# A change to a kernel

A Trainium2 kernel in Tile. Each change is traced through the code before it is run; then its result is given, and at the end why.

## The inputs

From the reference program:

~~~python
D_MODEL = 1024
BATCH = 1
SEQ = 512
DEPTH = 2
N_MIXERS = 3
N_SSD_LAYERS = (DEPTH + 2) // N_MIXERS
N_S5_LAYERS = (DEPTH + 1) // N_MIXERS
N_DSA_LAYERS = DEPTH // N_MIXERS
NORM_EPS = 1e-6
FFN_DIM = 2816
SSD_INNER = 2 * D_MODEL
SSD_HEAD_DIM = 64
SSD_HEADS = SSD_INNER // SSD_HEAD_DIM
SSD_GROUPS = 8
SSD_HEADS_PER_GROUP = SSD_HEADS // SSD_GROUPS
SSD_STATE = 128
SSD_CONV = 4
SSD_CONV_DIM = SSD_INNER + 2 * SSD_GROUPS * SSD_STATE
SSD_PROJ = SSD_INNER + SSD_CONV_DIM + SSD_HEADS
SCAN_CHUNK_MAX = 256
S5_GROUP_WIDTH = 16
S5_GROUPS = D_MODEL // S5_GROUP_WIDTH
S5_STATE = 64
ATTN_HEADS = 16
ATTN_HEAD_DIM = D_MODEL // ATTN_HEADS
IDX_HEADS = 8
IDX_DIM = 64
TOPK_MAX = 256
QUERY_BLOCK = 128
ROPE_THETA = 10000.0
DSA_Q = ATTN_HEADS * ATTN_HEAD_DIM
DSA_PROJ = DSA_SPLITS[-1] + IDX_HEADS
kernel_name = "hybrid_ssd_s5_dsa_macaron"
~~~

The reference program's inputs, by name, type and shape:

~~~text
x: float32 [1, 512, 1024]
ffn1_norm: float32 [2, 1024]
ffn1_w_in: float32 [2, 1024, 5632]
ffn1_w_out: float32 [2, 2816, 1024]
mix_norm: float32 [2, 1024]
ffn2_norm: float32 [2, 1024]
ffn2_w_in: float32 [2, 1024, 5632]
ffn2_w_out: float32 [2, 2816, 1024]
ssd_in_proj: float32 [1, 1024, 6176]
ssd_conv_w: float32 [1, 4, 4096]
ssd_conv_b: float32 [1, 4096]
ssd_dt_bias: float32 [1, 32]
ssd_a_log: float32 [1, 32]
ssd_d: float32 [1, 32]
ssd_gate_norm: float32 [1, 2048]
ssd_out_proj: float32 [1, 2048, 1024]
s5_b_re: float32 [1, 64, 64, 16]
s5_b_im: float32 [1, 64, 64, 16]
s5_c_re: float32 [1, 64, 16, 64]
s5_c_im: float32 [1, 64, 16, 64]
s5_lam_re: float32 [1, 64, 64]
s5_lam_im: float32 [1, 64, 64]
s5_log_step: float32 [1, 64]
s5_d: float32 [1, 1024]
s5_glu_w: float32 [1, 1024, 2048]
s5_glu_b: float32 [1, 2048]
dsa_in_proj: float32 [0, 1024, 1736]
dsa_out_proj: float32 [0, 1024, 1024]
final_norm: float32 [1024]
~~~

## The kernel

This version passes the check below. Parts that the changes do not touch are left out, as marked.

~~~python
import math
from contextlib import ExitStack
import concourse.bass as bass
import concourse.tile as tile
from concourse import mybir
from concourse.masks import make_identity
from concourse._compat import with_exitstack
F32 = mybir.dt.float32
F32R = mybir.dt.float32r
I32 = mybir.dt.int32
AF = mybir.ActivationFunctionType
OP = mybir.AluOpType
AX = mybir.AxisListType
T = 512
D = 1024
KD = 8
FF = 2816
FT = 22
PARTS = ((0, 8), (8, 15), (15, 22))
NG = 8
EPS = 1e-6
MAGIC = 12582912.0
MAN = {mybir.EngineType.PE}
STAGES = ["f1_0", "ssd", "f2_0", "f1_1", "s5", "f2_1"]
@with_exitstack
def trunk_kernel(ctx, tc, x, ffn1_norm, ffn1_w_in, ffn1_w_out, mix_norm, ffn2_norm, ffn2_w_in, ffn2_w_out,
# ... lines 27 to 30 left out
    V, S, G, PE = nc.vector, nc.scalar, nc.gpsimd, nc.tensor
    const = ctx.enter_context(tc.tile_pool(name="const", bufs=1))
    wpool = ctx.enter_context(tc.tile_pool(name="wpool", bufs=3))
    hpool = ctx.enter_context(tc.tile_pool(name="hpool", bufs=8))
    work = ctx.enter_context(tc.tile_pool(name="work", bufs=2))
    psum = ctx.enter_context(tc.tile_pool(name="psum", bufs=4, space=bass.MemoryType.PSUM))
    dram = ctx.enter_context(tc.tile_pool(name="dram", bufs=1, space=bass.MemoryType.DRAM))
    def mm_ps():
        return psum.tile([128, 512], F32, tag="mm", name="mm", bufs=4)
    def aux_ps():
        return psum.tile([128, 512], F32, tag="aux", name="aux", bufs=4)
    def paced(dst, src):
        tc.keep_in_program_order(nc.sync.dma_start(dst, src))
    def rows_ap(src, r0, n, w=128):
        return bass.AP(tensor=src.tensor, offset=src.offset + r0 * w, ap=[[w, n], [1, w]])
    ident = const.tile([128, 128], F32, name="ident")
    make_identity(nc, ident)
    ones = const.tile([128, 128], F32, name="ones")
    V.memset(ones, 1.0)
    kmask = const.tile([128, 16], F32, name="kmask")
    qres = const.tile([128, 8], F32, name="qres")
    qsel = const.tile([128, 128], F32, name="qsel")
    def masks():
        V.tensor_reduce(kmask, ident.rearrange("p (k q) -> p k q", q=8), axis=AX.X, op=OP.add)
        V.tensor_reduce(qres, ident.rearrange("p (k q) -> p q k", q=8), axis=AX.X, op=OP.add)
        V.tensor_copy(qsel.rearrange("p (c q) -> p c q", q=8), qres[:, None, :].to_broadcast([128, 16, 8]))
    xT = [const.tile([128, T], F32, name=f"xT{d}") for d in range(KD)]
    pre_es, xin_es = ExitStack(), ExitStack()
    pre = pre_es.enter_context(tc.tile_pool(name="pre0", bufs=2))
    xin = xin_es.enter_context(tc.tile_pool(name="xin", bufs=1))
    xt4 = xin.tile([128, 4, D], F32, name="xt4")
    def x_in(j, eng):
        js = slice(j * 256, j * 256 + 256)
        tc.keep_in_program_order(eng.dma_start(xt4[:, :, js], x[0].rearrange("(t p) d -> p t d", p=128)[:, :, js]))
    vrow = [xin.tile([n, 128], F32, name=f"vrow{i}") for i, n in enumerate((104, 128, 18, 16))]
    cols = [const.tile([128, v.shape[0]], F32, name=f"cols{i}") for i, v in enumerate(vrow)]
    C = {"f1": (3, 0), "cw": (1, 0), "sd": (2, 0), "dtb": (2, 16), "al": (2, 17)}
    def cols_of(i):
        n = vrow[i].shape[0]
        p = aux_ps()
        PE.transpose(p[:, :n], vrow[i], ident[0:n, 0:n])
        V.tensor_copy(cols[i], p[:, :n])
    tc.keep_in_program_order(nc.scalar.dma_start(vrow[3], rows_ap(ffn1_norm, 0, 16)))
    x_in(0, nc.sync)
    warm = const.tile([128, 1], F32, name="warm")
    r = 0
    for nm, src, n in (("mix", mix_norm, 16), ("f2", ffn2_norm, 16), ("fin", final_norm, 8),
                       ("gn", ssd_gate_norm, 16), ("cb", ssd_conv_b, 32), ("gb", s5_glu_b, 16)):
# ... lines 79 to 82 left out
    sdr = xin.tile([16, 2], F32, name="sdr")
    G.dma_start(sdr, rows_ap(ssd_d, 0, 16, 2))
    for i, src in enumerate((ssd_dt_bias, ssd_a_log)):
        G.dma_start(vrow[2][16 + i:17 + i].rearrange("a (q h) -> a q h", q=4),
                    bass.AP(tensor=src.tensor, offset=src.offset, ap=[[32, 1], [0, 4], [1, 32]]))
    def late_cols():
        V.tensor_copy(vrow[2][0:16].rearrange("a (h p) -> a h p", p=64), sdr[:, :, None].to_broadcast([16, 2, 64]))
        for i in range(3):
            cols_of(i)
    def col(nm, j=0, n=1):
        i, r0 = C[nm]
        return cols[i][:, r0 + j:r0 + j + n]
    def both(*fs):
        return lambda: [f() for f in fs]
    def newton_rsqrt(ps4, n, scale):
        v = work.tile([128, 16], F32, name="nw_v")[:, :n]
        hv = work.tile([128, 16], F32, name="nw_h")[:, :n]
        y = work.tile([128, 16], F32, name="nw_y")[:, :n]
        a = work.tile([128, 16], F32, name="nw_a")[:, :n]
        V.tensor_scalar(v, ps4, scale, EPS, op0=OP.mult, op1=OP.add)
        V.tensor_scalar(hv, v, -0.5, None, op0=OP.mult)
        V.tensor_scalar(a.bitcast(I32), v.bitcast(I32), 1, None, op0=OP.logical_shift_right)
        V.tensor_scalar(y.bitcast(I32), a.bitcast(I32), -1, 0x5f3759df, op0=OP.mult, op1=OP.add)
        for _ in range(3):
# ... lines 107 to 109 left out
        return y
    def compact_sum(accs, p=None, first=True, last=True):
        p = p or aux_ps()
        for i, acc in enumerate(accs):
            for c in range(4):
                for q in range(4):
                    PE.matmul(p[q * 32:(q + 1) * 32, c:c + 1], acc[:, c * 128 + q * 32:c * 128 + q * 32 + 32],
                              ones[:, 0:1], start=first and i == 0 and c == 0, stop=last and i == len(accs) - 1,
                              skip_group_check=True)
        return p
    def bcast_rows(y4):
        p = aux_ps()
        for c in range(4):
            PE.transpose(p[:, c * 128:(c + 1) * 128], y4[:, c:c + 1].to_broadcast([128, 128]), ident)
        return p
    class Prep:
        def __init__(self, kind, gain, sink=None):
            self.kind, self.gain, self.sink = kind, gain, sink
            self.H, self.L = [None] * KD, [None] * KD
            self.acc = None
            self.later = []
        def square(self, d):
            sq = work.tile([128, T], F32, name="sq")
            S.activation(sq, xT[d], AF.Square)
            if d == 0:
                self.acc = work.tile([128, T], F32, name="acc", bufs=1)
                V.tensor_copy(self.acc, sq)
            elif d < KD - 1:
                V.tensor_tensor(self.acc, self.acc, sq, op=OP.add)
            else:
                self.sq = sq
        def take(self, d):
            g = col(self.gain[0], self.gain[1] + d)
            if self.kind == "hilo":
                h = hpool.tile([128, T], F32R, name="hH")
                S.activation(h, xT[d], AF.Copy, scale=g)
                lo = hpool.tile([128, T], F32R, name="hL")
                V.scalar_tensor_tensor(lo, xT[d], g, h.bitcast(F32), op0=OP.mult, op1=OP.subtract)
                self.H[d], self.L[d] = h, lo
                self.square(d)
            else:
                self.square(d)
                self.later.append(self.sink(d, g))
        def sums(self):
            self.ps = compact_sum([self.acc, self.sq])
        def flush(self):
            while self.later:
                self.later.pop(0)()
        def finish(self):
            self.y4 = newton_rsqrt(self.ps[:, 0:4], 4, 1.0 / D)
            if self.kind == "hilo":
                self.rbc = work.tile([128, T], F32, name="rbc")
                S.copy(self.rbc, bcast_rows(self.y4))
    def fetch_w(src, kt, eng=None):
        st = wpool.tile([128, KD, 128], F32, name="wst", bufs=4)[:, :kt]
        i = (eng or nc.sync).dma_start(st, src.rearrange("(k p) c -> p k c", p=128))
        return st, i
    def load_w(src, kt, eng=None):
        return split_w(fetch_w(src, kt, eng)[0], kt)
    def split_w(st, kt):
        hi = wpool.tile([128, KD, 128], F32R, name="whi", bufs=3)[:, :kt]
        S.copy(hi, st)
        lo = wpool.tile([128, KD, 128], F32R, name="wlo", bufs=3)[:, :kt]
        V.tensor_tensor(lo, st, hi.bitcast(F32), op=OP.subtract)
        return hi, lo
    def proj(ps, w, H, L, first=True, last=True):
        hi, lo = w
        n = len(H)
        for k in range(n):
            PE.matmul(ps, hi[:, k], H[k], start=first and k == 0, stop=False)
            PE.matmul(ps, hi[:, k], L[k], start=False, stop=False)
            PE.matmul(ps, lo[:, k], H[k], start=False, stop=last and k == n - 1)
    def ffn(pr, w_in, w_out, nxt, fill=(), ready=(), done=(), pad=0):
        fill, ready, done = list(fill), list(ready), list(done)
        def pop():
            if fill:
                fill.pop(0)()
        with tc.tile_pool(name="ffn", bufs=2) as fp:
            if pad:
                fp.tile([128, pad // 4], F32, name="pad", bufs=1)
            for a, b in PARTS:
                AH, AL = [], []
                for f in range(a, b):
                    if done:
                        pg, pu = done.pop(0)
                    else:
                        pg, pu = mm_ps(), mm_ps()
                        wg = ready.pop(0) if ready else load_w(w_in[:, f * 128:(f + 1) * 128], KD)
                        proj(pg, wg, pr.H, pr.L)
                        if f == 0:
                            pr.sums()
                        wu = ready.pop(0) if ready else load_w(w_in[:, FF + f * 128:FF + (f + 1) * 128], KD)
                        proj(pu, wu, pr.H, pr.L)
                        if f == 0:
                            pr.finish()
                    gt = fp.tile([128, T], F32, name="gt")
                    V.tensor_tensor(gt, pg, pr.rbc, op=OP.mult)
                    S.activation(gt, gt, AF.Silu)
                    up = fp.tile([128, T], F32, name="up")
                    V.tensor_tensor(up, pu, pr.rbc, op=OP.mult)
                    V.tensor_tensor(up, up, gt, op=OP.mult)
                    ah = fp.tile([128, T], F32R, name="ah", bufs=8)
                    S.copy(ah, up)
                    al = fp.tile([128, T], F32R, name="al", bufs=8)
                    V.tensor_tensor(al, up, ah.bitcast(F32), op=OP.subtract)
                    AH.append(ah)
                    AL.append(al)
                    pop()
                for d in range(KD):
                    po = mm_ps()
                    proj(po, load_w(w_out[a * 128:b * 128, d * 128:(d + 1) * 128], b - a), AH, AL)
                    V.scalar_tensor_tensor(xT[d], po, 0.5, xT[d], op0=OP.mult, op1=OP.add)
                    if b == FT:
                        nxt.flush()
                        nxt.take(d)
                    pop()
            while fill:
                fill.pop(0)()
        nxt.flush()
        if nxt.kind != "hilo":
            nxt.sums()
            nxt.finish()
    def ssd(pr, nxt):
        w_in, w_out = ssd_in_proj[0], ssd_out_proj[0]
        with ExitStack() as es:
            sc = es.enter_context(tc.tile_pool(name="ssdc", bufs=1))
            sp = es.enter_context(tc.tile_pool(name="ssd", bufs=2))
            sp.tile([128, 24], F32, name="pad", bufs=1)
            def dec2():
                m = sp.tile([128, 2, T], F32, name="dec")
                return m[:, 0], m[:, 1]
            wd = wpool.tile([128, KD, 128], F32, name="wst", bufs=4)
            nc.sync.dma_start(wd[:, :, 0:32], w_in[:, 6144:6176].rearrange("(k p) c -> p k c", p=128))
            for q in range(1, 4):
                G.tensor_copy(wd[:, :, q * 32:(q + 1) * 32], wd[:, :, 0:32])
            pd = mm_ps()
            proj(pd, split_w(wd, KD), pr.H, pr.L)
            pr.sums()
            pf = mm_ps()
            proj(pf, load_w(w_in[:, 4096:4224], KD), pr.H, pr.L)
            pr.finish()
            v = sp.tile([128, T], F32, name="y")
            V.tensor_tensor(v, pd, pr.rbc, op=OP.mult)
            V.tensor_scalar(v, v, col("dtb"), None, op0=OP.add)
            ax, ex = dec2()
            V.scalar_tensor_tensor(ax, v, -1.0, v, op0=OP.mult, op1=OP.max)
            S.activation(ex, ax, AF.Exp, scale=-1.0)
            w1 = sp.tile([128, T], F32, name="cv")
            V.tensor_scalar(w1, ex, 1.0, None, op0=OP.add)
            ln = sp.tile([128, T], F32, name="y")
            S.activation(ln, w1, AF.Ln)
            rw, dt = dec2()
            S.activation(rw, ln, AF.Exp, scale=-1.0)
            V.scalar_tensor_tensor(w1, w1, -1.0, ex, op0=OP.add, op1=OP.subtract)
            V.tensor_tensor(w1, w1, rw, op=OP.mult)
            V.scalar_tensor_tensor(dt, v, 0.0, ln, op0=OP.max, op1=OP.add)
            V.tensor_tensor(dt, dt, w1, op=OP.subtract)
            acol = sc.tile([128, 1], F32, name="acol")
            S.activation(acol, col("al"), AF.Exp)
            V.tensor_scalar(acol, acol, -1.0, None, op0=OP.mult)
            dA = sp.tile([128, T], F32, name="y")
            V.tensor_scalar(dA, dt, acol, None, op0=OP.mult)
            rst = sp.tile([128, 4, 128], F32, tag="cb", name="rst", bufs=1)
            V.memset(rst, 1.0)
            V.memset(rst[:, :, 0:1], 0.0)
            cs = sp.tile([128, T], F32, name="y")
            V.tensor_tensor_scan(cs, rst.rearrange("p a b -> p (a b)"), dA, 0.0, op0=OP.mult, op1=OP.add)
            cse = sc.tile([128, 4], F32, name="cse")
            V.tensor_copy(cse, cs[:, 127::128])
            ew = sp.tile([128, T], F32, name="cv")
# ... lines 280 to 282 left out
            dce = sc.tile([128, 4], F32, name="dce")
# ... lines 284 to 288 left out
            tok = sc.tile([128, 4, 128], F32, name="tok")
            d_cs = dram.tile([32, T], F32, name="d_cs")
            nc.sync.dma_start(d_cs, cs[0:32])
            def cs_rows(dst, h, parts):
                n = dst.shape[-1]
                G.dma_start(dst, bass.AP(tensor=d_cs.tensor, offset=d_cs.offset + h * T + T - n,
                                         ap=[[0, parts]] + [[T, k] for k in dst.shape[1:-1]] + [[1, n]]))
            dd = sp.tile([32, 4, 32], F32, name="dd", bufs=1)
            V.tensor_tensor(dd, ident[0:32, None, 0:32].to_broadcast([32, 4, 32]),
                            dce[0:32, :, None].to_broadcast([32, 4, 32]), op=OP.mult)
            decS = sc.tile([128, 4, 32], F32, name="decS")
            def dt_tok():
                ptk = aux_ps()
                for c in range(4):
                    PE.transpose(ptk[:, c * 128:(c + 1) * 128], pack[:, c * 128:(c + 1) * 128], ident)
                V.tensor_copy(tok.rearrange("p a b -> p (a b)"), ptk)
                pds = aux_ps()
                PE.matmul(pds[:, :128], ones[0:32], dd.rearrange("p a b -> p (a b)"), start=True, stop=True)
                V.tensor_copy(decS.rearrange("p a b -> p (a b)"), pds[:, :128])
            def conv(ct):
# ... lines 309 to 316 left out
                cv = sp.tile([128, T], F32, name="cv")
# ... lines 318 to 322 left out
            def silu(cv, ct, nm):
                o = sp.tile([128, T], F32, name=nm)
                S.activation(o, cv, AF.Silu, bias=col("cb", ct))
                return o
            raws = [sc.tile([128, T + 4], F32, name=f"raw{i}") for i in range(2)]
            for raw in raws:
                V.memset(raw[:, 0:4], 0.0)
            YH, YL = [None] * 16, [None] * 16
            pend = []
            def pop():
                if pend:
                    pend.pop(0)()
            def out_rows(a, b, last=False):
                for d in range(KD):
                    po = mm_ps()
                    proj(po, load_w(w_out[a * 128:b * 128, d * 128:(d + 1) * 128], b - a), YH[a:b], YL[a:b])
                    V.tensor_tensor(xT[d], po, xT[d], op=OP.add)
                    if last:
                        nxt.take(d)
                    pop()
            def gate(ct, nm):
                p = mm_ps()
                proj(p, load_w(w_in[:, ct * 128:(ct + 1) * 128], KD), pr.H, pr.L)
                z = sp.tile([128, T], F32, name="cv")
                V.tensor_tensor(z, p, pr.rbc, op=OP.mult)
                sz = sp.tile([128, T], F32, name=nm)
                S.activation(sz, z, AF.Silu)
                return sz
            def scan(g, BT, CT, XS, SZ):
                st = {}
                def head():
# ... lines 354 to 357 left out
                    st["cb"] = sp.tile([128, T], F32, name="cb", bufs=1)
                    S.copy(st["cb"], pcb)
                    dtx = sp.tile([128, 4, 256], F32, name="dtx", bufs=1)
                    wx = sp.tile([128, 3, 256], F32, name="wx", bufs=1)
# ... lines 362 to 377 left out
                    btok = sp.tile([128, 384], F32, name="btok", bufs=1)
                    S.copy(btok, pbt[:, :384])
                    st["dtx"], st["wx"], st["bt"] = dtx, wx, btok
                def states():
                    SS = [None] * 4
# ... lines 383 to 386 left out
                    for c in range(3):
                        sn = sp.tile([128, 256], F32, name=f"st{c + 1}", bufs=1)
# ... lines 389 to 398 left out
                def rows(e):
                    h = 4 * g + 2 * e
                    m = sp.tile([128, 2, T], F32, name="dec")
                    cs_rows(m, h, 128)
                    ecs = sp.tile([128, T], F32, name="ecs")
                    for hh in range(2):
                        cs_rows(ecs[hh * 64:hh * 64 + 64, 128:], h + hh, 64)
                    G.affine_select(out=m.rearrange("p h (c t) -> p (h c) t", c=4),
                                    in_=m.rearrange("p h (c t) -> p (h c) t", c=4), compare_op=OP.is_ge, fill=-1e30,
                                    base=0, pattern=[[0, 8], [1, 128]], channel_multiplier=-1)
                    st["M", e], st["ecs", e] = m, ecs
                def exps(e):
                    m = st["M", e]
                    for hh in range(2):
                        h = 4 * g + 2 * e + hh
                        for c in range(4):
                            s = slice(c * 128, (c + 1) * 128)
                            tc.keep_in_program_order(
                                S.activation(m[:, hh, s], m[:, hh, s], AF.Exp, bias=tok[:, c, 32 + h:33 + h]))
                    ecs = st["ecs", e]
                    tc.keep_in_program_order(S.activation(ecs[:, 128:], ecs[:, 128:], AF.Exp))
                def decay(e):
                    m = st["M", e]
                    V.tensor_tensor(m, m, st["cb"][:, None, :].to_broadcast([128, 2, T]), op=OP.mult)
                def outp(e):
                    M = st["M", e]
# ... lines 425 to 437 left out
                    y = sp.tile([128, T], F32, name="y")
# ... lines 439 to 441 left out
                    sq = work.tile([128, T], F32, name="sq")
                    S.activation(sq, y, AF.Square)
                    st["y", e], st["sq", e] = y, sq
                def norm():
                    st["r"] = newton_rsqrt(compact_sum([st["sq", 0], st["sq", 1]])[:, 0:4], 4, 1.0 / 256)
                def final():
                    pb = bcast_rows(st["r"])
                    for e in range(2):
                        yn = st["y", e]
                        V.scalar_tensor_tensor(yn, yn, col("gn", 2 * g + e), pb, op0=OP.mult, op1=OP.mult)
                        yh = sp.tile([128, T], F32R, name="yh", bufs=8)
                        S.copy(yh, yn)
                        yl = sp.tile([128, T], F32R, name="yl", bufs=8)
                        V.tensor_tensor(yl, yn, yh.bitcast(F32), op=OP.subtract)
                        YH[2 * g + e], YL[2 * g + e] = yh, yl
                rows(0)
                def sums():
                    with tc.high_priority(4000):
                        norm()
# ... lines 461 to 465 left out
            for g in range(NG):
                BT = silu(conv(16 + g), 16 + g, "BT")
                pop()
                CT = silu(conv(24 + g), 24 + g, "CT")
                pop()
                XS, SZ = [], []
# ... lines 472 to 494 left out
    def s5_setup(pp, part):
        if part == 0:
            s5["H"] = dram.tile([128, 64, 128], F32, name="d_H")
            s5["P"] = dram.tile([128, 64, 256], F32, name="d_P")
            s5["t"] = [dram.tile([128, 2, 8, 64], F32, name=f"d_t{i}") for i in range(8)]
            s5["dT"] = const.tile([16, 64], F32, name="p_dT")
        d_H, d_P, d_t = s5["H"], s5["P"], s5["t"]
        st = {}
        def sm(nm, n=64):
            return pp.tile([128, n], F32, name="p_" + nm, bufs=1)
        def tt(o, a, b, op):
            V.tensor_tensor(o, a, b, op=op)
        def expf(o, src):
            a, n, r_, t = sm("ea"), sm("en"), sm("er"), sm("et")
            tc.keep_in_program_order(V.tensor_scalar(a, src, -87.0, 88.0, op0=OP.max, op1=OP.min))
# ... lines 510 to 523 left out
        def first_loads():
# ... lines 525 to 527 left out
            st["lrow"] = lrow = pp.tile([64, 2, 2, 64], F32, name="p_lrow", bufs=1)
# ... lines 529 to 531 left out
            st["drow"] = pp.tile([64, 16], F32, name="p_drow", bufs=1)
            G.dma_start(st["drow"], s5_d[0].rearrange("(g c) -> g c", c=16))
            sg = pp.tile([128, 2], F32, name="p_sg", bufs=1)
# ... lines 535 to 538 left out
        def load_b(i):
            if i == 0:
                st["B1"] = pp.tile([128, 64, 16], F32, name="p_B1", bufs=1)
            gs = slice(i * 8, i * 8 + 8)
            for h, src in enumerate((s5_b_re, s5_b_im)):
                paced(st["B1"][h * 64:h * 64 + 64, gs], src[0, gs].rearrange("g p c -> p g c"))
        def swap_b():
            st["B2"] = pp.tile([128, 64, 16], F32, name="p_B2", bufs=1)
            for h in range(2):
                paced(st["B2"][h * 64:h * 64 + 64], st["B1"][64 - h * 64:128 - h * 64])
        def load_c():
            st["crow"] = pp.tile([128, 8, 3, 64], F32, name="p_crow", bufs=1)
            for j, src in enumerate((s5_c_re, s5_c_im, s5_c_re)):
                paced(st["crow"][:, :, j], src[0].rearrange("(i a) c p -> (a c) i p", a=8))
        def rows():
            lrow = st["lrow"]
            p = aux_ps()
            for i in range(2):
                PE.transpose(p[:, i * 64:(i + 1) * 64], lrow[:, i].rearrange("g a b -> g (a b)"), ident[0:64, 0:64])
            PE.transpose(p[0:16, 128:192], st["drow"], ident[0:64, 0:64])
            st["lr"], st["li"] = sm("lr"), sm("li")
            V.tensor_copy(st["lr"], p[:, 0:64])
            V.tensor_copy(st["li"], p[:, 64:128])
            V.tensor_copy(s5["dT"], p[0:16, 128:192])
        def zeros():
            zz = pp.tile([16, 112], F32, name="p_zz", bufs=1)
            G.memset(zz, 0.0)
            ov = d_P.rearrange("(c q) g m -> q c g m", q=8)
            for q in range(1, 8):
                paced(ov[q, :, :, 128:128 + 16 * q], zz[:, None, 0:16 * q].to_broadcast([16, 64, 16 * q]))
        def c_cols(i):
            if i == 0:
                st["C"] = pp.tile([128, 2, 64, 16], F32, name="p_C", bufs=1)
            p = aux_ps()
            for k in range(2):
                for j in range(2):
                    tc.keep_in_program_order(PE.transpose(
                        p[:, j * 256 + k * 128:j * 256 + k * 128 + 128],
                        st["crow"][:, 2 * i + k, j:j + 2].rearrange("g a b -> g (a b)"), ident))
            S.copy(st["C"][:, :, 16 * i:16 * i + 16].rearrange("p a g c -> p a (g c)"),
                   p.rearrange("p (a n) -> p a n", a=2))
        def lam():
# ... lines 581 to 608 left out
            PR = pp.tile([128, 9, 64], F32, name="p_PR", bufs=1)
            PI = pp.tile([128, 9, 64], F32, name="p_PI", bufs=1)
# ... lines 611 to 614 left out
            tA = pp.tile([128, 8, 64], F32, name="p_tA", bufs=1)
            def cmul(oR, oI, aR, aI, bR, bI, t_):
                tt(oR, aR, bR, OP.mult)
                tt(t_, aI, bI, OP.mult)
                tt(oR, oR, t_, OP.subtract)
                tt(oI, aR, bI, OP.mult)
                tt(t_, aI, bR, OP.mult)
                tt(oI, oI, t_, OP.add)
# ... lines 623 to 644 left out
            ER = pp.tile([128, 8, 64], F32, tag="p_w", name="p_ER", bufs=5)
            EI = pp.tile([128, 8, 64], F32, tag="p_w", name="p_EI", bufs=5)
# ... lines 647 to 650 left out
            for nm, e in (("ER", ER), ("EI", EI)):
                st[nm] = pp.tile([128, 64, 8], F32, name="p_r" + nm, bufs=1)
# ... lines 653 to 657 left out
            s5["rho"] = const.tile([128, 64], F32, name="rho")
            V.tensor_copy(s5["rho"], ea)
            V.tensor_scalar(s, s, st["sg"][:, 0:1], None, op0=OP.mult)
            def usq(cc, ss):
                tt(t, cc, ss, OP.mult)
                tt(cc, cc, cc, OP.mult)
                tt(d1, ss, ss, OP.mult)
                tt(den, cc, d1, OP.add)
                tt(cc, cc, d1, OP.subtract)
                V.tensor_scalar(den, den, -1.0, 2.0, op0=OP.mult, op1=OP.add)
                tt(cc, cc, den, OP.mult)
                V.scalar_tensor_tensor(ss, t, 2.0, den, op0=OP.mult, op1=OP.mult)
            for _ in range(3):
                usq(c, s)
            UC = pp.tile([128, 6, 64], F32, name="p_UC", bufs=1)
            US = pp.tile([128, 2, 6, 64], F32, name="p_US", bufs=1)
# ... lines 674 to 684 left out
        def tables(i):
            gs = slice(i * 8, i * 8 + 8)
            cs = pp.tile([128, 2, 8, 64], F32, name="p_cs", bufs=2)
            tb = pp.tile([128, 2, 8, 32], F32, name="p_tb", bufs=1)
# ... lines 689 to 702 left out
        def ops(i):
            gs = slice(i * 4, i * 4 + 4)
            Ht = pp.tile([128, 4, 16, 8], F32, tag="p_w", name="p_Ht", bufs=5)
            t2 = pp.tile([128, 4, 9, 16], F32, tag="p_w", name="p_t2", bufs=5)
            def bm(a, m):
                return a[:, :, gs].rearrange("p m g -> p g m")[:, :, :, None].to_broadcast([128, 4, m, 16])
            def bc(a, m):
                return a[:, :, None, :].to_broadcast([128, 4, m, 16])
            def be(a):
                return a[:, gs][:, :, None, :].to_broadcast([128, 4, 16, 8])
            def bb(a):
                return a[:, :, :, None].to_broadcast([128, 4, 16, 8])
# ... lines 715 to 720 left out
            G9 = pp.tile([128, 4, 9, 16], F32, tag="p_w", name="p_G9", bufs=5)
# ... lines 722 to 725 left out
        def ops_pe(i):
# ... lines 727 to 732 left out
            hs = pp.tile([128, 4, 128], F32, tag="p_w", name="p_hs", bufs=5)
# ... lines 734 to 739 left out
            if i % 2 == 0:
                st["ks"] = pp.tile([16, 8, 128], F32, name="p_ks", bufs=1)
# ... lines 742 to 753 left out
        def save(names):
            for nm in names:
                s5[nm] = dram.tile(list(st[nm].shape), F32, name="d_" + nm)
                G.dma_start(s5[nm], st[nm])
        def restore(names):
            for nm in names:
                v = s5[nm]
                n = math.prod(v.shape[1:])
                t_ = pp.tile([128, n], F32, name="p_" + nm, bufs=1)
                if len(v.shape) == 4:
                    st[nm] = t_.rearrange("p (z a b) -> p z a b", z=v.shape[1], a=v.shape[2])
                else:
                    st[nm] = t_.rearrange("p (a b) -> p a b", a=v.shape[1])
                paced(st[nm], v)
# ... lines 768 to 780 left out
    def s5_sink(d, g):
        hp = s5["up"].tile([128, 8, 64], F32, name="s5u")
        S.activation(hp.rearrange("p q k -> p k q"), xT[d].rearrange("p (k q) -> p k q", q=8), AF.Copy, scale=g)
        if "u" not in s5:
            s5["u"] = [dram.tile([128, 8, 64], F32, name=f"d_u{i}") for i in range(KD)]
        nc.scalar.dma_start(s5["u"][d], hp)
        return lambda: None
# ... lines 788 to 790 left out
    def in_ops(i):
        if i not in s5_in:
            sp = s5["op"]
            U = sp.tile([128, 8, 64], F32, name="U", bufs=4)
            H = sp.tile([128, 8, 128], F32, name="opH", bufs=2)
            nc.sync.dma_start(H, s5["H"][:, gs8(i)])
            nc.sync.dma_start(U, s5["u"][i].rearrange("(g c) q k -> (c q) g k", c=16))
            tb = sp.tile([128, 2, 8, 64], F32, name="tb", bufs=3)
            nc.sync.dma_start(tb, s5["t"][i])
            s5_in[i] = U, H, tb
        return s5_in[i]
    def out_ops(i, h):
        if (i, h) not in s5_out:
            P_ = s5["op"].tile([128, 4, 256], F32, name="opP", bufs=5)
            nc.sync.dma_start(P_, s5["P"][:, i * 8 + h * 4:i * 8 + h * 4 + 4])
            s5_out[i, h] = P_
        return s5_out[i, h]
    NR = 2
    res = {}
    def glu_cols(j):
        c0 = (j % 2) * D + (j // 2) * 128
        return s5_glu_w[0, :, c0:c0 + 128]
    def res_w(j):
        st = wpool.tile([128, KD, 128], F32, name="wst", bufs=4)
        nc.sync.dma_start(st, glu_cols(j).rearrange("(k p) c -> p k c", p=128))
        hi = [hpool.tile([128, 4, 128], F32R, tag="hH", name="hH") for _ in range(2)]
        lo = [hpool.tile([128, 4, 128], F32R, tag="hL", name="hL") for _ in range(2)]
        for i in range(2):
            S.copy(hi[i], st[:, 4 * i:4 * i + 4])
            V.tensor_tensor(lo[i], st[:, 4 * i:4 * i + 4], hi[i].bitcast(F32), op=OP.subtract)
        res[j] = (hi, lo)
    def s5_stage(pr, nxt):
        with ExitStack() as es:
            sp = es.enter_context(tc.tile_pool(name="s5", bufs=2))
            rm = s5["op"].tile([128, 4, 16], F32, name="rm", bufs=1)
# ... lines 826 to 829 left out
            rL = s5["op"].tile([128, 64], F32, name="rL", bufs=1)
            V.tensor_copy(rL, p[:, 0:64])
            GH, GL = [None] * KD, [None] * KD
            def scan(i):
                U, W, tb = in_ops(i)
                V.tensor_tensor(U, U, rL[:, None, :].to_broadcast([128, 8, 64]), op=OP.mult)
                rh = sp.tile([128, 8, 64], F32, name="rh", bufs=1)
# ... lines 837 to 844 left out
                z1 = sp.tile([128, T], F32, name="z1", bufs=1)
                z2 = sp.tile([128, 8, 64], F32, name="z2")
# ... lines 847 to 851 left out
                z = sp.tile([128, 8, 64], F32, name="z", bufs=1)
                V.tensor_tensor_scan(fl(z), fl(rh), z1, 0.0, op0=OP.mult, op1=OP.add)
                v1 = sp.tile([128, 8, 64], F32, name="v1")
                v2 = sp.tile([128, 8, 64], F32, name="z2")
# ... lines 856 to 862 left out
            def mix(i, ins, gy):
                for h in range(2):
                    py = aux_ps()
                    for w, first in ((128, True), (0, False)):
                        for g in range(4):
                            for e in range(2):
                                PE.matmul(py[e * 64:e * 64 + 64, g * 128:g * 128 + 128], ins[e][0 if first else 1][:, h * 4 + g],
                                          out_ops(i + e, h)[:, g, w:w + 128], start=first and g == 0,
                                          stop=not first and g == 3, skip_group_check=True)
                    S.activation(gy[:, :, h * 4:h * 4 + 4].rearrange("p q g c -> p g q c"),
                                 py.rearrange("p (g q c) -> p g q c", g=4, q=8), AF.Gelu_apprx_tanh)
            def channels(i, gy):
                for e in range(2):
                    GH[i + e] = sp.tile([128, T], F32R, name="gh", bufs=8)
                    GL[i + e] = sp.tile([128, T], F32R, name="gl", bufs=8)
# ... lines 878 to 887 left out
            def glu_k(i):
                for j in range(2 * NR):
                    hi, lo = res[j]
                    proj(rps[j], (hi[i // 4][:, i % 4:i % 4 + 1], lo[i // 4][:, i % 4:i % 4 + 1]), GH[i:i + 1],
                         GL[i:i + 1], first=i == 0, last=i == KD - 1)
            def glu_out(d, pv, pg):
                sg = sp.tile([128, T], F32, tag="z2", name="sg")
                S.activation(sg, pg, AF.Sigmoid, bias=col("gb", 8 + d))
                V.scalar_tensor_tensor(sg, pv, col("gb", d), sg, op0=OP.add, op1=OP.mult)
                xv = xT[d].rearrange("p (k q) -> p q k", q=8)
                V.tensor_tensor(xv, xv, sg.rearrange("p (q k) -> p q k", q=8), op=OP.add)
                nxt.take(d)
            ins = {}
            for i in range(0, KD + 2, 2):
                if i < KD:
                    ins[i] = scan(i), scan(i + 1)
                if i:
                    gy = sp.tile([128, 8, 8, 16], F32, name="gy", bufs=1)
# ... lines 906 to 909 left out
                if i:
                    channels(i - 2, gy)
            p0, w0 = aux_ps(), load_w(glu_cols(2 * NR), KD, eng=G)
            n0 = KD - 2
            proj(p0, [w_[:, :n0] for w_ in w0], GH[:n0], GL[:n0], last=False)
            for i in (KD - 2, KD - 1):
                glu_k(i)
            proj(p0, [w_[:, n0:] for w_ in w0], GH[n0:], GL[n0:], first=False)
            for d in range(NR):
                glu_out(d, rps[2 * d], rps[2 * d + 1])
            for d in range(NR, KD):
                pp = []
                for j in (2 * d, 2 * d + 1):
                    if j == 2 * NR:
                        pp.append(p0)
                        continue
                    pp.append(aux_ps() if d in (2, 3) else mm_ps())
                    proj(pp[-1], load_w(glu_cols(j), KD, eng=G), GH, GL)
                glu_out(d, *pp)
    fin = {}
    def fin_sink(d, g):
        if "o" not in fin:
            fin["o"] = fin["p"].tile([128, 4, D], F32, name="fo", bufs=1)
        xg = fin["p"].tile([128, T], F32, name="xg")
        S.activation(xg, xT[d], AF.Copy, scale=g)
        def rows():
            p = aux_ps()
            for t in range(4):
                PE.transpose(p[:, t * 128:(t + 1) * 128], xg[:, t * 128:(t + 1) * 128], ident)
            V.tensor_copy(fin["o"][:, :, d * 128:(d + 1) * 128], p.rearrange("p (t c) -> p t c", t=4))
        return rows
    op_es, up_es = ExitStack(), ExitStack()
    def prep_for(st):
        if st is None:
            fin["p"] = ctx.enter_context(tc.tile_pool(name="fin", bufs=2))
            return Prep("final", ("fin", 0), fin_sink)
        if st == "ssd":
            return Prep("hilo", ("mix", 0))
        if st == "s5":
            s5["op"] = op_es.enter_context(tc.tile_pool(name="s5op", bufs=2))
            s5["up"] = up_es.enter_context(tc.tile_pool(name="s5u", bufs=2))
            return Prep("s5", ("mix", 8), s5_sink)
        L = int(st[-1])
        return Prep("hilo", (st[:2], 8 * L))
    stages = list(STAGES)
    stages.append(None)
    prep = prep_for(stages[0])
    pre0 = s5_setup(pre, 0)
    wq = []
    def first_w(j, eng):
        c0 = (j % 2) * FF + (j // 2) * 128
        st_, ins = fetch_w(ffn1_w_in[0][:, c0:c0 + 128], KD, eng)
        tc.keep_in_program_order(ins)
        wq.append(st_)
    first_w(0, nc.sync)
    x_in(1, nc.sync)
    first_w(1, nc.sync)
    x_in(2, nc.sync)
    x_in(3, nc.sync)
    first_w(2, nc.sync)
    first_w(3, nc.sync)
    done = [(mm_ps(), mm_ps()) for _ in range(2)]
    with tc.manual_schedule(engines={mybir.EngineType.Activation, mybir.EngineType.DVE, mybir.EngineType.PE}):
        xps, w = {}, {}
        def turn(d):
            xps[d] = aux_ps()
            for t in range(4):
                PE.transpose(xps[d][:, t * 128:(t + 1) * 128], xt4[:, t, d * 128:(d + 1) * 128], ident)
        def split_x(d):
            p, g = xps[d], col(prep.gain[0], prep.gain[1] + d)
            prep.H[d] = hpool.tile([128, T], F32R, name="hH")
            S.activation(prep.H[d], p, AF.Copy, scale=g)
            prep.L[d] = hpool.tile([128, T], F32R, name="hL")
            V.scalar_tensor_tensor(prep.L[d], p, g, prep.H[d].bitcast(F32), op0=OP.mult, op1=OP.subtract)
        def part(i, j, k, n=1):
            proj(done[i][j], [w_[:, k:k + n] for w_ in w[2 * i + j]], prep.H[k:k + n], prep.L[k:k + n], first=k == 0,
                 last=k + n == KD)
        S.activation(warm, ones[:, 0:1], AF.Copy, scale=ones[:, 0:1])
        cols_of(3)
        def keep_x(d):
            if d % 2:
                S.copy(xT[d], xps[d])
            else:
                V.tensor_copy(xT[d], xps[d])
        def ready_x(d):
            split_x(d)
            keep_x(d)
# ... lines 997 to 1036 left out
        before = [s for s in stages[:stages.index("s5")] if s[0] == "f"]
        s5_pre = before[-3:-1]
    for i, s in enumerate(stages[:-1]):
        pr, prep = prep, prep_for(stages[i + 1])
        nxt = prep
        if s == "ssd":
            with tc.manual_schedule(engines=MAN):
                ssd(pr, nxt)
        elif s == "s5":
            with tc.manual_schedule(engines=MAN):
                s5_stage(pr, nxt)
            op_es.close()
        else:
            L = int(s[-1])
            wi, wo = (ffn1_w_in, ffn1_w_out) if s[:2] == "f1" else (ffn2_w_in, ffn2_w_out)
            if s in s5_pre[:1]:
                ffn(pr, wi[L], wo[L], nxt, fill=pre0, ready=ready, done=done, pad=224)
                pre_es.close()
            elif s in s5_pre:
                with tc.tile_pool(name="pre1", bufs=2) as pp:
                    ffn(pr, wi[L], wo[L], nxt, fill=s5_setup(pp, 1))
            elif stages[i + 1] == "s5":
                fill = [lambda: None] * 46
                for j in range(2):
                    for h in range(2):
                        fill[24 + 4 * h + 2 * j] = lambda j=j, h=h: out_ops(j, h)
                for j in range(2):
                    fill[40 + 2 * j] = lambda j=j: in_ops(j)
                fill[44] = lambda: out_ops(2, 0)
                for j in range(2 * NR):
                    fill[39 + 2 * j] = lambda j=j: res_w(j)
                ffn(pr, wi[L], wo[L], nxt, fill=fill)
                up_es.close()
            else:
                ffn(pr, wi[L], wo[L], nxt)
    for t in range(4):
        if t % 2:
            V.tensor_scalar(fin["o"][:, t], fin["o"][:, t], prep.y4[:, t:t + 1], None, op0=OP.mult)
        else:
            S.activation(fin["o"][:, t], fin["o"][:, t], AF.Copy, scale=prep.y4[:, t:t + 1])
        (nc.sync, nc.scalar)[t % 2].dma_start(out[0, t * 128:(t + 1) * 128, :], fin["o"][:, t])
_INS = ["x", "ffn1_norm", "ffn1_w_in", "ffn1_w_out", "mix_norm", "ffn2_norm", "ffn2_w_in", "ffn2_w_out",
        "ssd_in_proj", "ssd_conv_w", "ssd_conv_b", "ssd_dt_bias", "ssd_a_log", "ssd_d", "ssd_gate_norm",
        "ssd_out_proj", "s5_b_re", "s5_b_im", "s5_c_re", "s5_c_im", "s5_lam_re", "s5_lam_im", "s5_log_step", "s5_d",
        "s5_glu_w", "s5_glu_b", "final_norm"]
_OUTS = [((1, 512, 1024), "float32")]
def kernel(**inputs):
    import numpy as _np
    import concourse.bacc as _bacc
    import concourse.tile as _tile
    from concourse import mybir as _mybir
    from concourse.bass_utils import run_bass_kernel_spmd as _run
    nc = _bacc.Bacc("TRN2", target_bir_lowering=False, num_devices=1)
    arrays, args = {}, []
    for name in _INS:
        a = _np.ascontiguousarray(inputs[name])
        arrays[f"in_{name}_dram"] = a
        args.append(nc.dram_tensor(f"in_{name}_dram", a.shape, _mybir.dt.from_np(a.dtype), kind="ExternalInput").ap())
    for i, (shape, dtype) in enumerate(_OUTS):
        dt = _mybir.dt.from_np(_np.dtype(dtype))
        args.append(nc.dram_tensor(f"out_{i}_dram", shape, dt, kind="ExternalOutput").ap())
    with _tile.TileContext(nc, schedule_with_timeline_sim=True) as tc:
        trunk_kernel(tc, *args)
    r = _run(nc, [arrays], core_ids=[0])
    return r.results[0]["out_0_dram"]
~~~

## The check

Each version is built for the chip and then run in the instruction-level simulator with its race detector on. The run must end, and the outputs must be finite and agree with the reference within bounds. A version can fail by a data race, a semaphore race, a deadlock, NaN or inf, wrong values, a read of memory that it has not written, or a refusal by the build. The simulator fills memory that was never written with NaN and refuses most reads of bytes that still belong to an earlier tile. Tile gives a tile its slot at its first write; tiles of one tag take their slots in the order in which the code first writes them, while other ready work may be reordered; a deadlock over slots is found when the kernel is built.

## Change 1, to the kernel above

~~~diff
--- before.py
+++ after.py
@@ -223,6 +223,180 @@
                         nxt.flush()
                         nxt.take(d)
                     pop()
+            while fill:
+                fill.pop(0)()
+        nxt.flush()
+        if nxt.kind != "hilo":
+            nxt.sums()
+            nxt.finish()
+    def accumulate(dst, src):
+        G.dma_start(dst, src, accum_op=OP.add)
+    def ffn7(pr, w_in, w_out, nxt, plain, fill=(), late=None):
+        fill = list(fill)
+        def pop():
+            if fill:
+                fill.pop(0)()
+        c0, c1 = slice(0, 256), slice(256, 512)
+        es = ExitStack()
+        with tc.tile_pool(name="ffn7", bufs=8) as fp:
+            sv = es.enter_context(tc.tile_pool(name="seven", bufs=2, side="right"))
+            TH, TL = [None] * 4, [None] * 4
+            def wsrc(j, k0, k1):
+                return w_in[k0 * 128:k1 * 128, j:j + 128].rearrange("(k p) c -> p k c", p=128)
+            def combine(k):
+                u, v = sv.tile([128, T], F32, name="gt"), sv.tile([128, T], F32, name="up")
+                S.activation(u, xT[k], AF.Copy, scale=col(pr.gain[0], pr.gain[1] + k))
+                S.activation(v, xT[k + 4], AF.Copy, scale=col(pr.gain[0], pr.gain[1] + k + 4))
+                t = sv.tile([128, 12, 128], F32, tag="wu", name="tf", bufs=3)[:, :8].rearrange("p (j c) q -> p j (c q)", j=4)
+                V.tensor_tensor(t[:, 1], u[:, c0], u[:, c1], op=OP.subtract)
+                V.tensor_tensor(t[:, 3], v[:, c1], u[:, c1], op=OP.subtract)
+                V.scalar_tensor_tensor(t[:, 2], t[:, 1], -1.0, v[:, c1], op0=OP.mult, op1=OP.subtract)
+                V.scalar_tensor_tensor(t[:, 0], t[:, 2], -1.0, v[:, c0], op0=OP.mult, op1=OP.subtract)
+                TH[k] = sv.tile([128, 4, 256], F32R, name="th", bufs=4)
+                S.copy(TH[k], t)
+                TL[k] = sv.tile([128, 4, 256], F32R, name="tl", bufs=4)
+                V.tensor_tensor(TL[k], t, TH[k].bitcast(F32), op=OP.subtract)
+            def four(st):
+                h = sv.tile([128, 4, 128], F32R, name="vh", bufs=4)
+                S.copy(h, st)
+                lo = sv.tile([128, 4, 128], F32R, name="vl", bufs=4)
+                V.tensor_tensor(lo, st, h.bitcast(F32), op=OP.subtract)
+                return h, lo
+            def weights(f):
+                g, _ = fetch_w(w_in[:, f * 128:(f + 1) * 128], KD)
+                u = sv.tile([128, 12, 128], F32, name="wu", bufs=3)
+                j = FF + f * 128
+                nc.sync.dma_start(u[:, 0:4], wsrc(j, 0, 4))
+                nc.sync.dma_start(u[:, 4:12], wsrc(j, 0, 8))
+                z = u[:, 0:4]
+                W = {}
+                accumulate(z, g[:, 0:4])
+                accumulate(u[:, 4:8], u[:, 8:12])
+                h, lo = split_w(g, KD)
+                W[1], W[2] = (h[:, 0:4], lo[:, 0:4]), (h[:, 4:8], lo[:, 4:8])
+                W[7] = four(z)
+                accumulate(z, u[:, 8:12])
+                W[6] = four(z)
+                h, lo = split_w(u[:, 4:12], KD)
+                W[5], W[4] = (h[:, 0:4], lo[:, 0:4]), (h[:, 4:8], lo[:, 4:8])
+                accumulate(z, g[:, 4:8])
+                W[3] = four(z)
+                return W
+            def mul(ps, w, mh, ml, first=False):
+                hi, lo = w
+                for k in range(4):
+                    PE.matmul(ps[:, c0], hi[:, k], mh[k], start=first and k == 0, stop=False, skip_group_check=True)
+                    PE.matmul(ps[:, c0], hi[:, k], ml[k], start=False, stop=False, skip_group_check=True)
+                    PE.matmul(ps[:, c0], lo[:, k], mh[k], start=False, stop=k == 3, skip_group_check=True)
+            def half(i, c):
+                return [h[:, c] for h in pr.H[4 * i:4 * i + 4]], [l[:, c] for l in pr.L[4 * i:4 * i + 4]]
+            def comb(j):
+                return [t[:, j] for t in TH], [t[:, j] for t in TL]
+            def gated(up, sign, gt, AH, AL):
+                V.scalar_tensor_tensor(up, up, sign, gt, op0=OP.mult, op1=OP.mult)
+                ah = fp.tile([128, T], F32R, name="ah")
+                S.copy(ah, up)
+                al = fp.tile([128, T], F32R, name="al")
+                V.tensor_tensor(al, up, ah.bitcast(F32), op=OP.subtract)
+                AH.append(ah)
+                AL.append(al)
+            class Pair:
+                def __init__(self, W, AH, AL):
+                    self.W, self.out = W, (AH, AL)
+                    self.gt, self.up = sv.tile([128, T], F32, name="gt"), sv.tile([128, T], F32, name="up")
+                def gate(self):
+                    self.A, self.B = mm_ps(), mm_ps()
+                    mul(self.A, self.W[1], *half(0, c0), first=True)
+                    S.copy(self.gt[:, c0], self.A[:, c0])
+                    mul(self.B, self.W[2], *half(1, c0), first=True)
+                    V.tensor_tensor(self.gt[:, c0], self.gt[:, c0], self.B[:, c0], op=OP.add)
+                    V.tensor_tensor(self.gt[:, c0], self.gt[:, c0], pr.rbc[:, c0], op=OP.mult)
+                def mid(self):
+                    self.E = aux_ps()
+                    mul(self.A, self.W[6], *comb(2))
+                    S.copy(self.up[:, c0], self.A[:, c0])
+                    mul(self.E, self.W[7], *comb(3), first=True)
+                def up2(self):
+                    mul(self.A, self.W[5], *comb(1))
+                    S.copy(self.up[:, c1], self.A[:, c0])
+                    V.tensor_tensor(self.up[:, c1], self.up[:, c1], self.E[:, c0], op=OP.add)
+                def gate2(self):
+                    mul(self.A, self.W[3], *half(1, c1))
+                    V.tensor_tensor(self.gt[:, c1], self.A[:, c0], pr.rbc[:, c1], op=OP.mult)
+                    S.activation(self.gt, self.gt, AF.Silu)
+                def up1(self):
+                    mul(self.E, self.W[4], *comb(0))
+                    V.tensor_tensor(self.up[:, c0], self.up[:, c0], self.E[:, c0], op=OP.add)
+                    V.tensor_tensor(self.gt, self.gt, pr.rbc, op=OP.mult)
+                    gated(self.up, -1.0, self.gt, *self.out)
+            W = None
+            for a, b in PARTS:
+                AH, AL = [], []
+                prev = None
+                for f in range(a, b):
+                    if f < plain:
+                        pg, pu = mm_ps(), mm_ps()
+                        proj(pg, load_w(w_in[:, f * 128:(f + 1) * 128], KD), pr.H, pr.L)
+                        if f == 0:
+                            pr.sums()
+                        proj(pu, load_w(w_in[:, FF + f * 128:FF + (f + 1) * 128], KD), pr.H, pr.L)
+                        if f == 0:
+                            pr.finish()
+                        if f == plain - 1:
+                            W = weights(plain)
+                        gt, up = sv.tile([128, T], F32, name="gt"), sv.tile([128, T], F32, name="up")
+                        V.tensor_tensor(gt, pg, pr.rbc, op=OP.mult)
+                        S.activation(gt, gt, AF.Silu)
+                        V.tensor_tensor(up, pu, pr.rbc, op=OP.mult)
+                        gated(up, 1.0, gt, AH, AL)
+                        if f >= plain - 2:
+                            for k in ((0, 1) if f == plain - 2 else (2, 3)):
+                                combine(k)
+                        pop()
+                        continue
+                    p = Pair(W, AH, AL)
+                    W = weights(f + 1) if f + 1 < FT else None
+                    p.gate()
+                    if prev:
+                        prev.gate2()
+                    p.mid()
+                    if prev:
+                        prev.up1()
+                    p.up2()
+                    prev = p
+                    pop()
+                n = b - a
+                if b == FT:
+                    pass
+                pos, ws = [], []
+                def part(d, k0, k1):
+                    proj(pos[d], [w_[:, k0:k1] for w_ in ws[d]], AH[k0:k1], AL[k0:k1], first=k0 == 0, last=k1 == n)
+                for d in range(KD):
+                    ws.append(load_w(w_out[a * 128:b * 128, d * 128:(d + 1) * 128], n))
+                    pos.append(mm_ps())
+                    if d == 0:
+                        part(0, 0, n - 2)
+                        prev.gate2()
+                        prev.up1()
+                        if b == FT:
+                            es.close()
+                            if late:
+                                late()
+                        continue
+                    if d == 1:
+                        part(1, 0, n - 2)
+                        part(0, n - 2, n)
+                        part(1, n - 2, n)
+                        outs = (0, 1)
+                    else:
+                        part(d, 0, n)
+                        outs = (d,)
+                    for e in outs:
+                        V.scalar_tensor_tensor(xT[e], pos[e], 0.5, xT[e], op0=OP.mult, op1=OP.add)
+                        if b == FT:
+                            nxt.flush()
+                            nxt.take(e)
+                        pop()
             while fill:
                 fill.pop(0)()
         nxt.flush()
@@ -941,7 +1115,6 @@
     op_es, up_es = ExitStack(), ExitStack()
     def prep_for(st):
         if st is None:
-            fin["p"] = ctx.enter_context(tc.tile_pool(name="fin", bufs=2))
             return Prep("final", ("fin", 0), fin_sink)
         if st == "ssd":
             return Prep("hilo", ("mix", 0))
@@ -1068,7 +1241,10 @@
                 ffn(pr, wi[L], wo[L], nxt, fill=fill)
                 up_es.close()
             else:
-                ffn(pr, wi[L], wo[L], nxt)
+                def late():
+                    fin["p"] = ctx.enter_context(tc.tile_pool(name="fin", bufs=2, side="right"))
+                with tc.manual_schedule(engines=MAN):
+                    ffn7(pr, wi[L], wo[L], nxt, 3, late=late)
     for t in range(4):
         if t % 2:
             V.tensor_scalar(fin["o"][:, t], fin["o"][:, t], prep.y4[:, t:t + 1], None, op0=OP.mult)
~~~

### Trace

**1. Hunks in order.**
- `accumulate`: an adding DMA issued from GpSimd.
- `ffn7`: new function. It opens pool `ffn7` (`ah`, `al`, 8 buffers) and right-side pool `seven` (`gt`, `up`, `wu`, `th`, `tl`, `vh`, `vl`). It reuses `wst` (4), `whi` and `wlo` (3 each), and PSUM tags `mm` and `aux` (4 each).
- `prep_for(None)` no longer opens `fin`; `late()` opens it on the right side.
- The last stage, `f2_1`, calls `ffn7(..., 3, late=late)` under `manual_schedule(engines=MAN)`, with `MAN` holding only PE.

**2. Is the seven-product algebra right?** Write g1, g2, u1, u2 for the gate and up weight halves, x1, x2 for the input halves, and a, b for the token halves `c0`, `c1`.
`combine` gives t1 = x1a − x1b, t3 = x2b − x1b, t2 = −t1 − x2b and t0 = −t2 − x2a.
`weights` gives W7 = u1+g1, W6 = g1+u1+u2, W5 = u1+u2, W4 = u2 and W3 = g1+g2+u1+u2.
This is Winograd's form with the up rows negated. A collects W1·x1a, then W6·t2, W5·t1 and W3·x2b, and ends as gate(b). The x1b terms are +g1 −(u1+u2) +(u1+u2), leaving g1; x2b keeps g2.
The copies of A after W6 and W5, plus E, give minus up. `gated(up, -1.0, ...)` restores the sign. The algebra closes.

**3. Is token normalisation mixed across halves?** `combine` uses `xT` times the gain without the row norm. `pr.rbc[:, c0]` and `pr.rbc[:, c1]` scale only finished outputs, and up receives its factor through `self.gt, self.gt, pr.rbc`. `combine` runs at f=1 and f=2, before any `xT[e]` update. Closed.

**4. PSUM bits.** `first and k == 0` starts A, B and E once each, in separate banks. Later `mul` calls use start=False on the same `c0` columns, whose bits are set, so they add. The Trainium skill's PSUM page says a synchronised read in the middle of a group is allowed, and Tile orders the copies against the next matmul. Closed.

**5. Accumulating DMAs.** They leave from GpSimd with fp32 on both sides, and the Trainium skill's DMA page makes accumulation an SWDGE feature. It also warns that another access to the same bytes must wait for completion. Here `z` is loaded, added to, read by `four(z)` and added to again, all through one tile `u`, whose accesses Tile orders. Closed.

**6. Space.** Visible bytes per partition:
- const about 19,648; `wpool` 16,384 + 12,288 + 12,288 = 40,960; `hpool` 32,768; `work` 4,096 + 2,048 + 4,096 + 512 = 10,752. Subtotal 104,128.
- `ffn7` 2·8·2,048 = 32,768.
- `seven` 4,096 + 4,096 + 18,432 + 16,384 + 16,384 + 8,192 + 8,192 = 75,776.

The total is 212,672. The Trainium skill's SBUF page gives about 208 KiB usable, so very little remains. Omitted lines could add a tile, so a refusal for space is possible but not shown. `fin` opens only after `es.close()`, which frees the right side.

**7. Slots of `vh`, `wu` and `mm`.** `vh` takes three tiles per f, and W3 of f−1 lives until `prev.gate2()`. Four slots cover 7's W3 plus 8's three. `wu` has three slots; its contents are consumed by splits and adds without PE. `mm` holds A(f−1), A(f) and B(f), so at most three before the next pair. At the output loop A(7) and `pos[0]` fit. These close.

**8. Slots of `whi`, steady trips.** Each `weights(f)` makes two `whi` tiles: fa (W1, W2) and fb (W5, W4). fa dies after `gate(f)`; fb dies only after `up1(f)`, which PE issues one trip later as `prev.up1()`.
Trip f=3: 3a and 3b exist, and `weights(4)` writes 4a in the third slot. 4b takes 3a's slot after `p.gate()`.
Trip f=4: 5a and 5b need slots. PE runs gate(4) on 4a, gate2(3), mid(4), up1(3) freeing 3b, then up2(4) on 4b. Slots of 3b and 4a become free with no dependence on 5a. The steady loop closes.

**9. `whi` at the part boundary, f=7.** PARTS starts with (0, 8), so f=7 is the last trip of the first part. `W = weights(f + 1) if f + 1 < FT else None` still prepares f=8, writing 8a and 8b. PE then issues gate(7), gate2(6), mid(7), up1(6), up2(7). Gate(7) frees 7a and up1(6) frees 6b, so 8a and 8b take those slots. 7b holds the third, because `mul(self.E, self.W[4], *comb(0))` of f=7 has not been issued.
Can the output loop obtain a slot? At d=0, `ws.append(load_w(...))` calls `split_w`, which first writes another `whi` tile, out0. All three slots are held by 7b, 8a and 8b.

**10. Which can be released?**
- 7b needs `prev.up1()`, issued at d=0 after `part(0, 0, n - 2)`. With n=8 that part multiplies `ws[0]` chunks 0 to 5, so it reads out0.
- 8a needs gate(8), and 8b needs up1(8); both come in the second part, after the whole output loop.

PE is held to program order by `manual_schedule(engines=MAN)`, so up1(7) cannot go ahead of `part(0, ...)`. First writes of one tag keep code order, so out0 cannot take a slot ahead of 8b. Thus out0 waits for 7b, 7b waits for up1(7), up1(7) stands behind `part(0)` on PE, and `part(0)` waits for out0. `wlo`, also three slots, closes the same cycle.

**11. Does ACT or DVE reordering break it?** These engines are free to reorder, but the cycle's links are slot release and PE order. No other work frees a `whi` slot. Nothing in the diff raises `bufs=3`. The cycle holds on every schedule that keeps PE order.

**12. Remaining places.** At the last part `weights` is not called for f=22, so d=0 there has room. The second boundary, f=14 with `weights(15)`, repeats the cycle.

**13. Weighing.** The values, PSUM use and adding DMAs hold up. Space is tight but fits on the visible sum. The `whi` and `wlo` cycle at the first part boundary is certain under PE program order and would be found while the kernel is built. The forecast is a deadlock, with a space refusal the remote alternative.

Verdict before the run: it deadlocks (chance of passing: 9 in 100).

### Result

The version deadlocked.

~~~text
DeadlockException: Deadlock detected!
Tile whi_14981 (needed by I-14982, InstTensorCopy from kernel.py::171) is waiting for a slot of tag 'whi' (without tag= or offset=, a tile's tag is its name) of pool 'wpool' (bufs=3); all of that tag's slots are held by whi_14735, whi_14855, whi_14868.
Tile wst_15140 (needed by I-15141, InstDMACopy from kernel.py::165) is waiting for a slot of tag 'wst' (without tag= or offset=, a tile's tag is its name) of pool 'wpool' (bufs=4); all of that tag's slots are held by wst_14979, wst_15037, wst_15076, wst_15108.
Tile wu_15638 (needed by I-15639, InstDMACopy from kernel.py::269) is waiting for a slot of tag 'wu' (without tag= or offset=, a tile's tag is its name) of pool 'seven' (bufs=3); all of that tag's slots are held by wu_15272, wu_15372, wu_15505.
If the tiles on a line above must be live at the same time, raise bufs= for their tag or give some of them another tag.
  line 1274, in kernel: with _tile.TileContext(nc, schedule_with_timeline_sim=True) as tc:
~~~

## Trying a fix

Steps 9 and 10 found this fault: `whi_14981` is likely out0, and `whi_14735`, `whi_14855` and `whi_14868` are likely 7b, 8a and 8b, filling `bufs=3`. The `wst` and `wu` lines queue behind it. The next part's `weights` must follow the output loop.

~~~diff
--- before.py
+++ after.py
@@ -334,4 +334,6 @@
                 AH, AL = [], []
                 prev = None
+                if a >= plain:
+                    W = weights(a)
                 for f in range(a, b):
                     if f < plain:
@@ -356,5 +358,5 @@
                         continue
                     p = Pair(W, AH, AL)
-                    W = weights(f + 1) if f + 1 < FT else None
+                    W = weights(f + 1) if f + 1 < b else None
                     p.gate()
                     if prev:
~~~

At d=0 only 7b still holds a `whi` slot, so out0 and out1 fit, and up1(7) frees 7b. `weights(8)` and `weights(15)` now ask for slots after the eight output weights, all of whose matmuls precede theirs on PE. `wlo` follows the same count, and `vh` and `wu` lose early claims. No space is added. The remaining risk is an error in values or a race that the deadlock hid; the seven products recount correctly. Chance of passing: 85 in 100.

The patched version passed the check.

The run confirms that the `whi` cycle is gone at both part boundaries and that no second fault was behind it; no chip ran it. The patch cures the fault. It gives up the look-ahead across a boundary. "The next part's `weights` must follow the output loop" is too strong: by the code, a call after d = 1 inside the loop leaves one slot, enough for the later output tiles.

## Why change 1 failed

The deciding rule comes from `bufs=3` and `MAN` in the code and from Tile's slot order: a tile made ahead keeps its slot until its last reader on PE, and that reader cannot pass a matmul that waits for a slot of the same tag. Before the change, `load_w` made each pair of tiles just ahead of the `proj` that reads it, so none was held across the output loop.

On a chip. The build stops while the instructions are being ordered, so no program exists and nothing reaches a chip.

The trace in hindsight. Steps 9 and 10 decided it, and the message's three held `whi` slots fit their count. The id gap from whi_14735 to whi_14868, 133, equals that from wu_15372 to wu_15505, which suits tiles one trip apart. Step 7 is false where `wu` is "consumed by splits and adds without PE": `split_w(u[:, 4:12], KD)` needs a `whi` slot, and PE products release those, so `wu` also appears in the message. Step 6's doubt over space is settled by the patched version, which passed with every pool and size unchanged. Step 10's claim that `wlo` closes the same cycle follows from the code but is not printed in the message. Step 12's second boundary was not reached by the failing build; the patch covers it too. No deciding step rested on left-out lines.

To carry over. When a loop prepares the next trip's tiles ahead, check its last trip before any other code that draws on the same tag. Count which slots are held there, and whether an engine kept in program order must run that code before their last readers.
